# A change to a kernel

A Trainium2 kernel in Tile for eight cores. Each change is traced through the code before it is run; then its result is given, and at the end why.

## The inputs

From the reference program:

~~~python
D_MODEL = 1024
BATCH = 1
SEQ = 512
DEPTH = 2
CTX_LEN = 256
GRID_W = 64
ROPE_THETA = 10000.0
RMS_EPS = 1e-6
QBLK = 128
NEG_INF = -1e30
N_BRANCH = 3
MLA_HEADS = 8
MLA_NOPE = 64
MLA_ROPE = 32
MLA_V = 64
MLA_Q_RANK = 384
MLA_KV_RANK = 256
MLA_WIDTH = MLA_HEADS * MLA_V
MLA_SCALE = (MLA_NOPE + MLA_ROPE) ** -0.5
SWA_HEADS = 8
SWA_KV_HEADS = 2
SWA_GROUP = SWA_HEADS // SWA_KV_HEADS
SWA_HEAD_DIM = 64
SWA_WIDTH = SWA_HEADS * SWA_HEAD_DIM
SWA_KV_WIDTH = SWA_KV_HEADS * SWA_HEAD_DIM
WINDOW = 128
SWA_BAND = QBLK + 2 * WINDOW
SWA_SCALE = SWA_HEAD_DIM ** -0.5
AX_HEADS = 8
AX_KV_HEADS = 2
AX_GROUP = AX_HEADS // AX_KV_HEADS
AX_HEAD_DIM = 64
AX_WIDTH = AX_HEADS * AX_HEAD_DIM
AX_KV_WIDTH = AX_KV_HEADS * AX_HEAD_DIM
AX_SCALE = AX_HEAD_DIM ** -0.5
KV_SPLITS = (MLA_KV_RANK, MLA_ROPE, SWA_KV_WIDTH, SWA_KV_WIDTH, AX_KV_WIDTH, AX_KV_WIDTH)
Q_SPLITS = (MLA_Q_RANK, SWA_WIDTH, AX_WIDTH, MLA_WIDTH, SWA_WIDTH, AX_WIDTH, N_BRANCH * D_MODEL)
def setup_float32(seed: int = 0) -> dict:
    key = jax.random.key(0)
    ks = jax.random.split(key, 20)
    D = D_MODEL
    f32 = jnp.float32
    def nrm(k, shape, scale):
        return jax.random.normal(k, shape, f32) * scale
    return {
        'x': nrm(ks[0], (BATCH, SEQ, D), 1.0),
        'c': nrm(ks[1], (BATCH, D), 1.0),
        'ctx': nrm(ks[2], (BATCH, CTX_LEN, D), 1.0),
        'c_ctx': nrm(ks[3], (D,), 1.0),
        'ada_w': nrm(ks[4], (DEPTH, D, 3 * D), 0.5 * D ** -0.5),
        'ada_b': nrm(ks[5], (DEPTH, 3 * D), 0.02),
        'norm_w': 1.0 + nrm(ks[6], (DEPTH, D), 0.1),
        'w_in': nrm(ks[7], (DEPTH, D, IN_WIDTH), D ** -0.5),
        'mla_q_norm': 1.0 + nrm(ks[8], (DEPTH, MLA_Q_RANK), 0.1),
        'mla_w_uq': nrm(ks[9], (DEPTH, MLA_Q_RANK, MLA_HEADS * (MLA_NOPE + MLA_ROPE)), MLA_Q_RANK ** -0.5),
        'mla_kv_norm': 1.0 + nrm(ks[10], (DEPTH, MLA_KV_RANK), 0.1),
        'mla_w_ukv': nrm(ks[11], (DEPTH, MLA_KV_RANK, MLA_HEADS * (MLA_NOPE + MLA_V)), MLA_KV_RANK ** -0.5),
        'swa_sink': nrm(ks[12], (DEPTH, SWA_HEADS), 0.5),
        'ax_q_norm': 1.0 + nrm(ks[13], (DEPTH, AX_HEAD_DIM), 0.1),
        'ax_k_norm': 1.0 + nrm(ks[14], (DEPTH, AX_HEAD_DIM), 0.1),
        'w_o_mla': nrm(ks[15], (DEPTH, MLA_WIDTH, D), MLA_WIDTH ** -0.5),
        'w_o_swa': nrm(ks[16], (DEPTH, SWA_WIDTH, D), SWA_WIDTH ** -0.5),
        'w_o_ax': nrm(ks[17], (DEPTH, AX_WIDTH, D), AX_WIDTH ** -0.5),
        'w_out': nrm(ks[18], (DEPTH, D, D), D ** -0.5),
        'final_norm_w': 1.0 + nrm(ks[19], (D,), 0.1),
    }
def setup_float32(seed=0):
    import zlib
    import numpy as np
    out = dict(_drawn_inputs(seed))
    spreads = {}
    factors = {'ctx': 4.329,
     'ada_b': 7.68,
     'norm_w': 6.974,
     'mla_q_norm': 8.0,
     'mla_w_uq': 4.461,
     'mla_kv_norm': 8.0,
     'swa_sink': 8.0,
     'ax_q_norm': 8.0,
     'ax_k_norm': 8.0}
    for name, (base, spread) in spreads.items():
        noise = np.random.default_rng([zlib.crc32(name.encode()), seed]).standard_normal(out[name].shape)
        drawn = base * np.exp(spread * noise) if base else spread * noise
        out[name] = jnp.asarray(drawn.astype(out[name].dtype))
    for name, factor in factors.items():
        out[name] = (out[name] * factor).astype(out[name].dtype)
    return out
def setup_inputs():
    return {k: jnp.asarray(v).astype(jnp.bfloat16) for k, v in setup_float32(0).items()}
~~~

## The kernel

This version passes the check below. Parts that the changes do not touch are left out, as marked.

~~~python
import numpy as np
from concourse import mybir
import concourse.bass as bass
F32 = mybir.dt.float32
F16 = mybir.dt.float16
BF = mybir.dt.bfloat16
F32R = mybir.dt.float32r
AF = mybir.ActivationFunctionType
OP = mybir.AluOpType
AX = mybir.AxisListType
RG = [list(range(8))]
EPS = 1e-6
MLA_SCALE = 96 ** -0.5
def input_shard_spec():
    return {"ada_w": (None, None, ("core_a", "core_b", "hbm"))}
def _rope_cols(t, valid):
    row, col = t // 64, t % 64
    def tab(d):
        f = 10000.0 ** (-np.arange(0, d, 2, dtype=np.float32) / np.float32(d))
        f = f.astype(np.float32)
        ar = row[:, None].astype(np.float32) * f
        ac = col[:, None].astype(np.float32) * f
        cos = np.concatenate([np.cos(ar), np.cos(ar), np.cos(ac), np.cos(ac)], 1)
        sin = np.concatenate([-np.sin(ar), np.sin(ar), -np.sin(ac), np.sin(ac)], 1)
        cos = np.where(valid[:, None], cos, 1.0)
        sin = np.where(valid[:, None], sin, 0.0)
        return cos, sin
    c64, s64 = tab(32)
    c32, s32 = tab(16)
    return np.concatenate([c64, s64, c32, s32], 1).astype(np.float32)
def _tables():
    own = np.zeros((8, 96, 192), np.float32)
    for r in range(8):
        loc = np.arange(96)
        t = 128 * (loc % 6) + 16 * r + loc // 6
        valid = t < 512
        own[r] = _rope_cols(np.where(valid, t, 0), valid)
    tt = np.arange(512)
    qt = _rope_cols(tt, tt < 512).reshape(4, 128, 192).transpose(1, 0, 2).copy()
    import ml_dtypes
    i = np.arange(128)
    ident = np.eye(128, dtype=np.float32)
    low = np.where(i[None, :] < i[:, None], -1e30, 0.0).astype(np.float32)
    up = np.where(i[None, :] > i[:, None], -1e30, 0.0).astype(np.float32)
    cb = np.concatenate([ident, low, up], 1).astype(ml_dtypes.bfloat16)
    return own, qt, cb, ident.astype(np.float16), ident
def kernel(tc, ins, outs):
    nc = tc.nc
    V, S, P, G = nc.vector, nc.scalar, nc.tensor, nc.gpsimd
    pid = nc.sync.partition_id()
    own_np, qt_np, cb_np, i16_np, i32_np = _tables()
    own_d = nc.inline_tensor(own_np, name="rope_own")
    qt_d = nc.inline_tensor(qt_np, name="rope_q")
    cb_d = nc.inline_tensor(cb_np, name="const_bf")
    i16_d = nc.inline_tensor(i16_np, name="const_id16")
    i32_d = nc.inline_tensor(i32_np, name="const_id32")
    import contextlib
    es = contextlib.ExitStack()
    with es:
        sb = es.enter_context(tc.sbuf_pool(name="sb", bufs=1))
        tmp = es.enter_context(tc.sbuf_pool(name="tmp", bufs=2))
        ppA = es.enter_context(tc.psum_pool(name="ppA", bufs=2))
        ppZ = es.enter_context(tc.psum_pool(name="ppZ", bufs=2))
        ppB = es.enter_context(tc.psum_pool(name="ppB", bufs=2))
        def psA(shape=(128, 512), dt=F32):
            return ppA.tile(list(shape), dt, tag="a", name="pa")
        def psZ(shape, dt=F32):
            return ppZ.tile(list(shape), dt, tag="z", name="pz")
        def psB(shape=(128, 2, 512), dt=F32):
            return ppB.tile(list(shape), dt, tag="b", name="pb")
        def mm(out, lhsT, rhs, start, stop):
            P.matmul(out, lhsT, rhs, start=start, stop=stop, skip_group_check=True)
        def dma(out, in_):
            nc.sync.dma_start(out=out, in_=in_)
        def adma(out, in_):
            nc.scalar.dma_start(out=out, in_=in_)
        ET = mybir.EngineType
        es.enter_context(tc.manual_schedule(engines={ET.DVE, ET.SP, ET.PE}))
        vecc = sb.tile([16, 128], BF, name="vecc")
        vec = sb.tile([64, 128], BF, name="vec")
        cb = sb.tile([128, 384], BF, name="cb")
        identb, mlow, mup = cb[:, 0:128], cb[:, 128:256], cb[:, 256:384]
        ada = [sb.tile([128, 8, 384], BF, name="ada0", tag="ada"), None]
        xs = sb.tile([96, 1024], BF, name="xs", tag="xs")
        xv = ins["x"][0].rearrange("(q r p) d -> r q p d", q=4, r=8, p=16)
        cv = ins["ctx"][0].rearrange("(q r p) d -> r q p d", q=2, r=8, p=16)
        id16 = sb.tile([128, 128], F16, name="id16")
        adw0 = ins["ada_w"][0].rearrange("(k p) c -> p k c", p=128)
        dma(ada[0][:, 0:4], adw0[:, 0:4])
        adma(vecc[0:8], ins["c"][0].rearrange("(j p) -> j p", p=128))
        adma(vecc[8:16], ins["c_ctx"].rearrange("(j p) -> j p", p=128))
        adma(cb[:], cb_d[:, :])
        pidA = nc.scalar.partition_id()
        for q in range(4):
            (adma if q < 2 else dma)(xs[16 * q:16 * q + 16], xv[bass.ds(pidA if q < 2 else pid, 1), q].rearrange("o p d -> (o p) d"))
        for q in range(2):
            (adma if q < 1 else dma)(xs[64 + 16 * q:80 + 16 * q], cv[bass.ds(pidA if q < 1 else pid, 1), q].rearrange("o p d -> (o p) d"))
        dma(ada[0][:, 4:8], adw0[:, 4:8])
        dma(vec[0:48], ins["ada_b"].rearrange("l (j p) -> (l j) p", p=128))
        dma(vec[48:64], ins["norm_w"].rearrange("l (j p) -> (l j) p", p=128))
        W = {}
        def gate(dst, src):
            V.tensor_copy(dst, src)
        def load_tok(l, ks, g=None):
            if ks[0] == 0:
                W["tok"] = sb.tile([128, 8, 1184], BF, name="wtok", tag="wtok")
            wv = ins["w_in"][l].rearrange("(k p) c -> p k c", p=128)
            for k in ks:
                if g is not None:
                    gate(W["tok"][0:1, k, 0:1], g)
                dma(W["tok"][:, k:k + 2, :], wv[:, k:k + 2, 0:1184])
        def load_cols(l, key, width, parts, g=None):
            if key not in W or W[key][0] != l:
                W[key] = (l, sb.tile([128, 8, width], BF, name="w" + key))
            t = W[key][1]
            wv = ins["w_in"][l].rearrange("(k p) c -> p k c", p=128)
            for o, c0, wd in parts:
                if g is not None:
                    gate(t[0:1, 0, o:o + 1], g)
                dma(t[:, :, o:o + wd], wv[:, :, bass.ds(pid * wd + c0, wd)])
        QP = ((0, 1184, 64), (64, 1696, 64))
        ZP = ((128, 2208, 64), (192, 2720, 64), (256, 3232, 64))
        GP = ((0, 3744, 128), (128, 4768, 128), (256, 5792, 128))
        def load_small(l):
            W["uq"] = sb.tile([128, 3, 96], BF, name="wuq")
            dma(W["uq"][:], ins["mla_w_uq"][l].rearrange("(k p) c -> p k c", p=128)[:, :, bass.ds(pid * 96, 96)])
            W["ukv"] = sb.tile([128, 2, 128], BF, name="wukv")
            dma(W["ukv"][:], ins["mla_w_ukv"][l].rearrange("(k p) c -> p k c", p=128)[:, :, bass.ds(pid * 128, 128)])
            W["sink"] = sb.tile([128, 1], BF, name="wsink")
            dma(W["sink"][:], ins["swa_sink"][l:l + 1, bass.ds(pid, 1)].partition_broadcast(128).rearrange("p o c -> p (o c)"))
        def load_norms(l):
            W["na"] = sb.tile([128, 128], BF, name="wna")
            dma(W["na"][:, 0:64], ins["ax_q_norm"][l:l + 1, :].partition_broadcast(128).rearrange("p o c -> p (o c)"))
            dma(W["na"][:, 64:128], ins["ax_k_norm"][l:l + 1, :].partition_broadcast(128).rearrange("p o c -> p (o c)"))
            W["nc"] = sb.tile([96, 640], BF, name="wnc")
            dma(W["nc"][:, 0:384], ins["mla_q_norm"][l:l + 1, :].partition_broadcast(96).rearrange("p o c -> p (o c)"))
            dma(W["nc"][:, 384:640], ins["mla_kv_norm"][l:l + 1, :].partition_broadcast(96).rearrange("p o c -> p (o c)"))
        def load_o(l):
            W["o"] = sb.tile([128, 3, 4, 1024], BF, name="wo", tag="wo")
            G.tensor_copy(W["o"][64:65, 2, 0, 0:1], kB["m"][64:65, 0, 0:1])
            for b, nm in ((2, "w_o_ax"), (1, "w_o_swa"), (0, "w_o_mla")):
                dma(W["o"][:, b], ins[nm][l].rearrange("(k p) c -> p k c", p=128))
        def load_out(l):
            W["out"] = sb.tile([128, 8, 1024], BF, name="wout", tag="wout")
            wv = ins["w_out"][l].rearrange("(k p) c -> p k c", p=128)
            for k in range(0, 8, 4):
                dma(W["out"][:, k:k + 4, :], wv[:, k:k + 4, :])
        load_tok(0, (0, 2))
        qtab = sb.tile([128, 4, 192], F32, name="qtab")
        qtab = sb.tile([128, 4, 192], F32, name="qtab")
        rown = sb.tile([96, 192], F32, name="rown")
        eps = sb.tile([128, 1], F32, name="eps")
        G.memset(eps[:], EPS)
        ones_r = sb.tile([128, 128], F32R, name="ones_r")
        G.memset(ones_r[:].bitcast(F32), 1.0)
        vx = {}
        for b in "msa":
            vx[b] = sb.tile([128, 6, 65], F16, name="vx" + b)
            G.memset(vx[b][:, :, 64:65], 2.0)
        kB = {}
        for b, kk in (("m", 96), ("s", 64), ("a", 64)):
            kB[b] = sb.tile([kk + 1, 8, 96], F16, name="kBx" + b)
            G.memset(kB[b][kk:kk + 1], 1.0)
        dumm = sb.tile([128, 1], F32, name="dumm")
        S.activation(dumm[:], eps[:], AF.Tanh)
        def warm(n):
            pw = psZ((128, 384))
            for _ in range(n):
                mm(pw[:], identb, cb[:], True, True)
        def table(fn, src):
            S.activation(dumm[0:src.shape[0]], src, fn, scale=0.0, bias=eps[0:src.shape[0]])
        pv = psA((128, 16), BF)
        P.transpose(pv[:], vecc[:, :], identb[0:16, 0:16])
        vc = sb.tile([128, 16], F32, name="vc")
        V.tensor_copy(vc[:], pv[:])
        th = tmp.tile([128, 16], F32, name="th")
        S.activation(th[:], vc[:], AF.Tanh, scale=0.5)
        table(AF.Sqrt, th[:, 0:1])
        sc2 = tmp.tile([128, 16], F32, name="sc2")
        V.scalar_tensor_tensor(sc2[:], th[:], 1.0, vc[:], OP.add, OP.mult)
        V.tensor_scalar_mul(sc2[:], sc2[:], 0.5)
        cs = sb.tile([128, 8, 4], F16, name="cs")
        scv = sc2[:].rearrange("p (t j) -> p j t", t=2)
        V.tensor_copy(cs[:, :, 0:2], scv)
        V.tensor_tensor(cs[:, :, 2:4], scv, cs[:, :, 0:2], OP.subtract)
        vt = sb.tile([128, 64], F32, name="vt")
        def mods(l):
            pm = psA((128, 3, 4))
            for i in range(3):
                for k in range(8):
                    mm(pm[:, i, :], ada[l][:, k, 128 * i:128 * i + 128], cs[:, k, :], k == 0, k == 7)
            mlo = tmp.tile([128, 3, 2], F32, name="mlo")
            V.tensor_copy(mlo[:], pm[:, :, 2:4])
            msrc = sb.tile([128, 3, 2], F32, name=f"msrc{l}")
            V.tensor_tensor(msrc[:], pm[:, :, 0:2], mlo[:], OP.add)
            mall = sb.tile([128, 8, 6], F32, name=f"mall{l}")
            return msrc, (mall[:], msrc[:].rearrange("p a b -> p (a b)"), "repeat", "R p f -> S p R f", {})
        def mods_end(l, item):
            mv = item[0].rearrange("p r (i g) -> p (r i) g", g=2)
            bias = vt[:, 24 * l:24 + 24 * l]
            nw = vt[:, 48 + 8 * l:56 + 8 * l]
            M = sb.tile([128, 24, 2], F32, name=f"M{l}")
            V.tensor_tensor(M[:], mv, bias.unsqueeze(2).to_broadcast([128, 24, 2]), OP.add)
            V.scalar_tensor_tensor(M[:, 8:16, :], M[:, 8:16, :], 1.0, nw.unsqueeze(2).to_broadcast([128, 8, 2]), OP.add, OP.mult)
            V.tensor_scalar_mul(M[:, 16:24, :], M[:, 16:24, :], 0.5)
            ME = sb.tile([128, 24, 6], F32, name=f"ME{l}")
            V.tensor_copy(ME[:, :, 0:4], M[:, :, 0:1].to_broadcast([128, 24, 4]))
            V.tensor_copy(ME[:, :, 4:6], M[:, :, 1:2].to_broadcast([128, 24, 2]))
            return ME
        def xchg(*groups):
            outs_ = [it[0] for g in groups for it in g]
            with tc.collective(replica_groups=RG, shared_outs=outs_, sems=len(groups)) as cc:
                incs = []
                for sem, items in zip(cc.sems, groups):
                    incs.append(0)
                    for dst, src, kind, pat, sizes in items:
                        incs[-1] += cc.remote_dma_broadcast_einops(dst, src, remote_sem=sem, sizes=sizes, **{kind: pat})
                for sem, inc, items in zip(cc.sems, incs, groups):
                    cc.wait_inc(sem, inc, acquire=[it[0] for it in items])
        xT0 = []
        for hf in range(2):
            px = psA((128, 4, 96), BF)
            for j in range(4):
                P.transpose(px[:, j, :], xs[:, 512 * hf + 128 * j:512 * hf + 128 * j + 128], identb[0:96, 0:96])
            xt_ = sb.tile([128, 4, 96], F32, name=f"xT0{hf}", tag=f"xT0{hf}")
            V.tensor_copy(xt_[:].rearrange("d j (p q) -> d j q p", q=6), px[:].rearrange("d j (q p) -> d j q p", q=6))
            xT0.append(xt_)
        M = [None, None]
        cosq = sb.tile([128, 6, 2, 64], F32, name="cosq")
        sinq = sb.tile([128, 4, 2, 64], F32, name="sinq")
        kc = sb.tile([96, 4, 64], F32, name="kc")
        ks_ = sb.tile([96, 4, 64], F32, name="ks")
        rqm = qtab[:, :, 128:192]
        def swp(ap):
            return ap.rearrange("p (a s d) -> p a s d", a=2, s=2)
        def tables(l):
            na = W["na"]
            wk = na[0:96, 64:128]
            if l == 0:
                V.tensor_copy(kc[:, 0:2], rown[:, 0:64].unsqueeze(1).to_broadcast([96, 2, 64]))
                V.tensor_copy(ks_[:, 0:2], rown[:, 64:128].unsqueeze(1).to_broadcast([96, 2, 64]))
            V.tensor_tensor(kc[:, 2, :], rown[:, 0:64], wk, OP.mult)
            for s in range(2):
                V.tensor_tensor(swp(ks_[:, 2, :])[:, :, s], swp(rown[:, 64:128])[:, :, s], swp(wk)[:, :, 1 - s], OP.mult)
            V.tensor_copy(kc[:, 3, :], kc[:, 2, :])
            V.tensor_copy(ks_[:, 3, :], ks_[:, 2, :])
# ... lines 247 to 250 left out
                V.tensor_copy(sinq[:, :, 0], qtab[:, :, 64:128])
                G.memset(cosq[:, 4:6, 0], 1.0)
                V.tensor_copy(cosq[:, 4:6, 1], wq.unsqueeze(1).to_broadcast([128, 2, 64]))
            V.tensor_tensor(cosq[:, 0:4, 1], qtab[:, :, 0:64], wq.unsqueeze(1).to_broadcast([128, 4, 64]), OP.mult)
            for a in range(2):
                for s in range(2):
                    o0, i0 = 32 * a + 16 * s, 32 * a + 16 * (1 - s)
                    V.tensor_tensor(sinq[:, :, 1, o0:o0 + 16], qtab[:, :, 64 + o0:80 + o0],
                                    wq[:, i0:i0 + 16].unsqueeze(1).to_broadcast([128, 4, 16]), OP.mult)
        def blk(ap):
            return ap.rearrange("p r (t q) -> p (r t) q", q=6)
        A2A = "R p S f -> S p R f"
        A2AV = "R (p q) S f -> S (R p) q f"
        A2AT = "R (S p) q d -> S (q p) R d"
        wi = {"m": 0, "s": 1, "a": 2}
        def start0():
            msrc, mit = mods(0)
            load_tok(0, (4, 6), msrc[0:1, 0, 0:1])
            dma(id16[:], i16_d[:, :])
            dma(rown[:], own_d[bass.ds(pid, 1)].rearrange("o p d -> (o p) d"))
            load_norms(0)
            load_cols(0, "qz", 320, QP)
            dma(qtab[:], qt_d[:, :, :])
            load_small(0)
            xchg([mit])
            pv2 = psA((128, 64), BF)
            P.transpose(pv2[:], vec[:, :], identb[0:64, 0:64])
            V.tensor_copy(vt[:], pv2[:])
            return mit
        def layer(l, xT):
            hl = l == 0
            nparts = 2 if hl else 1
            nT = 96 if l == 0 else 64
            nj = 6 if l == 0 else 4
            nq = 768 if l == 0 else 512
            jgroups = ((0, 4), (4, 2)) if nj == 6 else ((0, 4),)
            M_ = M[1]
            pr = psA((128, 96))
            for hf in range(2):
                sq = tmp.tile([128, 4, 96], F32R, name=f"sq{hf}", tag=f"t3b{hf}", bufs=1)
                S.activation(sq[:], xT[hf][:], AF.Square)
                for j in range(4):
                    mm(pr[:], ones_r[:], sq[:, j, :], (hf == 0) and (j == 0), (hf == 1) and (j == 3))
            if hl:
                mit0 = start0()
            warm(14)
            rs = tmp.tile([128, 96], F32, name="rs", bufs=1)
            S.activation(rs[:], pr[:], AF.Sqrt, scale=1.0 / 1024, bias=eps[:])
            V.reciprocal(rs[:], rs[:])
            h = tmp.tile([128, 8, 96], F32, name="h", tag="t3a", bufs=1)
            hh = sb.tile([128, 8, 96], F16, name="hh")
            if hl:
                hlo = sb.tile([128, 8, 96], F16, name="hlo", tag="hlo")
            def q4(t, hf):
                return t[:, 4 * hf:4 * hf + 4, :]
            def pq(ap):
                return ap.rearrange("d j (p q) -> d j p q", q=6)
            def mb(o, hf):
                return M_[:, o + 4 * hf:o + 4 * hf + 4, :].unsqueeze(2).to_broadcast([128, 4, 16, 6])
            rsb = rs[:].unsqueeze(1).to_broadcast([128, 4, 96])
            for hf in range(2):
                if hl:
                    V.tensor_tensor(q4(h, hf), xT[hf][:], rsb, OP.mult)
                else:
                    V.tensor_tensor(pq(q4(h, hf)), pq(xT[hf][:]), mb(8, hf), OP.mult)
            if hl:
                M_ = M[0] = mods_end(0, mit0)
            for hf in range(2):
                if hl:
                    V.tensor_tensor(pq(q4(h, hf)), pq(q4(h, hf)), mb(8, hf), OP.mult)
                else:
                    V.tensor_tensor(q4(h, hf), q4(h, hf), rsb, OP.mult)
                V.tensor_tensor(pq(q4(hh, hf)), pq(q4(h, hf)), mb(0, hf), OP.add)
            Hh = sb.tile([128, 8, 8, 96], F16, name="Hh")
            xi = [[(Hh[:], hh[:], "repeat", "R p k t -> S p k R t", {})]]
            if hl:
                for hf in range(2):
                    V.tensor_tensor(pq(q4(h, hf)), pq(q4(h, hf)), mb(0, hf), OP.add)
                    V.tensor_tensor(q4(hlo, hf), q4(h, hf), q4(hh, hf), OP.subtract)
                Hl = sb.tile([128, 8, 8, 96], F16, name="Hl", tag="wo")
                xi.append([(Hl[:], hlo[:], "repeat", "R p k t -> S p k R t", {})])
            xchg(*xi)
            if hl:
                tables(0)
                load_cols(0, "qz", 320, ZP, hlo[0:1, 0, 0:1])
            wt = W["tok"]
            pts = []
            segs = ((416, 800), (0, 416), (800, 1184))
            def tokseg(n, part):
                a, b = segs[n]
                if part == 0:
                    pts.append((psB if n < 2 else psA)((96, b - a)))
                    for k in range(8):
                        mm(pts[n][:], hh[:, k, :], wt[:, k, a:b], k == 0, (k == 7) and not hl)
                elif hl:
                    o = pts[n][:]
                    if a == 416:
                        o, a, b = pts[n][:, 128:256], 544, 672
                    for k in range(8):
                        mm(o, hlo[:, k, :], wt[:, k, a:b], False, k == 7)
            tokseg(0, 0)
            tokseg(1, 0)
            tokseg(0, 1)
            tokseg(1, 1)
            tokseg(2, 0)
            svp, akp, avp = pts[0][:, 0:128], pts[0][:, 128:256], pts[0][:, 256:384]
            ckv, kr, skp = pts[1][:, 0:256], pts[1][:, 256:288], pts[1][:, 288:416]
            ss = tmp.tile([96, 2], F32, name="ss")
            ssc = tmp.tile([96, 2], F32, name="ssc")
            junk = tmp.tile([96, 384], F32, name="junk", tag="junk", bufs=1)
            for g in range(2):
                S.activation(junk[:, 0:64], akp[:, 64 * g:64 * g + 64], AF.Square, accum_out=ss[:, g:g + 1])
            S.activation(ss[:], ss[:], AF.Sqrt, scale=1.0 / 64, bias=eps[0:96])
            V.reciprocal(ss[:], ss[:])
            kBs = sb.tile([64, 2, 8, 96], F16, name="kBs", tag="kBs")
            if hl:
                kAs = sb.tile([128, 2, 8, 96], F16, name="kAs", tag="gsrc")
            vsrc = {}
            def heads(t, b):
                return t[:, b].rearrange("p (g s) t -> p g s t", g=2)
            def kchain(b, src):
                bi = "sa".index(b)
                s3 = src.rearrange("p (g d) -> p g d", g=2)
                Kr = tmp.tile([96, 2, 64], F32, name="Kr", bufs=1)
                Kt = tmp.tile([96, 2, 64], F32, name="Kt", bufs=1)
# ... lines 376 to 384 left out
                if hl:
                    K3 = tmp.tile([96, 2, 3, 64], F16, name="K3", tag="K3" + b, bufs=1)
# ... lines 387 to 389 left out
                K1 = tmp.tile([96, 2, 64], F16, name="K1", tag="K3" + b, bufs=1)
                S.copy(K1[:], Kr[:])
                return K1
            def kcopy(b, K3):
                bi = "sa".index(b)
                if hl:
                    pk = ppZ.tile([128, 4, 96], F16, tag="z", name="pk")
# ... lines 397 to 402 left out
                else:
                    pk = ppZ.tile([64, 2, 96], F16, tag="z", name="pk")
# ... lines 405 to 409 left out
            for b, src in (("a", avp), ("s", svp)):
                vsrc[b] = sb.tile([96, 2, 4, 64], F16, name="v" + b)
# ... lines 412 to 420 left out
            def tokj(Ht, j, k):
                return blk(Ht[:, k])[:, :, j]
            pq_ = psB((128, 2, 4, 128))
            def qproj(Ht):
                for j in range(nj):
                    for k in range(8):
                        mm(pq_[:, j // 4, j % 4, :], tokj(Ht, j, k), wh[:, k, 0:128],
                           (k == 0) and Ht is Hh and j % 4 == 0, (k == 7) and (Ht is not Hh or not hl))
            qproj(Hh)
            if hl:
                qproj(Hl)
            q32 = tmp.tile([128, nj, 2, 64], F32, name="q32", tag="q32", bufs=1)
            for j0, n in jgroups:
                S.copy(q32[:, j0:j0 + n].rearrange("p j b d -> p j (b d)"), pq_[:, j0 // 4, 0:n])
            zt = sb.tile([128, 6, 192], F32, name="zt")
            tz = sb.tile([128, 6, 192], F16, name="tzz")
            def zproj(j):
                pz = psZ((128, 2, 192))
                for jj in range(2):
                    for k in range(8):
                        mm(pz[:, jj, :], tokj(Hh, j + jj, k), wh[:, k, 128:320], k == 0, k == 7)
                S.copy(zt[:, j:j + 2, :], pz[:])
            gsrc = sb.tile([128, 8, 3, nT], F16, name="gsrc", tag="gsrc")
            gd = sb.tile([128, 8, 3, nT], F16, name="gd")
            fillq = []
            inatt = [False]
            def fill(n):
                for _ in range(n):
                    if fillq:
                        fillq.pop(0)()
# ... lines 451 to 453 left out
                def unit(k0):
                    if k0 == 0:
                        st["p"] = (psA if inatt[0] else psZ)((128, 384 if nT == 96 else 512))
                    for k in range(k0, k0 + 2):
                        rhs = Hh[:, k, 4 * hf:4 * hf + 4, :] if nT == 96 else blk(Hh[:, k])[:, :, 0:4]
                        mm(st["p"][:], W["g"][1][:, k, c0:c0 + 128], rhs, k == 0, k == 7)
                    if k0 == 6:
                        src = st["p"][:].rearrange("p (r t) -> p r t", t=nT)
                        if nT == 96:
                            S.activation(gsrc[:, 4 * hf:4 * hf + 4, b, :], src, AF.Tanh, scale=0.5)
                        else:
                            S.activation(gsrc[:, :, b, :], src, AF.Tanh, scale=0.5)
# ... lines 466 to 469 left out
            KR = tmp.tile([96, 2, 32], F32, name="KR", bufs=1)
# ... lines 471 to 474 left out
            KRh = tmp.tile([96, nparts, 32], F16, name="KRh", bufs=1)
# ... lines 476 to 484 left out
            rsc = tmp.tile([96, 2], F32, name="rsc")
            V.reciprocal(rsc[:], ssc[:])
            cn = tmp.tile([96, 640], F32, name="cn", tag="t3c", bufs=1)
            V.scalar_tensor_tensor(cn[:, 384:640], ckv, rsc[:, 1:2], W["nc"][:, 384:640], OP.mult, OP.mult)
            V.scalar_tensor_tensor(cn[:, 0:384], cq, rsc[:, 0:1], W["nc"][:, 0:384], OP.mult, OP.mult)
            cn16 = tmp.tile([96, nparts, 640], F16, name="cn16", tag="t3d", bufs=1)
# ... lines 491 to 493 left out
            csrc = sb.tile([128, nparts * 5, 96], F16, name="csrc")
            if not hl:
                zproj(0)
            for i in range(nparts):
# ... lines 498 to 506 left out
            krs = sb.tile([64, 96], F16, name="krs")
            S.copy(krs[0:32 * nparts, :], pkr[0:32 * nparts, :])
            C = sb.tile([128, nparts * 5, 8, 96], F16, name="C", tag="wout")
            kmh = sb.tile([96, 8, 96], F16, name="kmh")
            gr = {"a": [], "s": []}
            kA = {}
            for b in "as":
                bi = "sa".index(b)
                if hl:
                    kA[b] = sb.tile([128, 8, 96], F16, name="kA_" + b)
                    gr[b].append((kA[b][:], kAs[:, bi], "rearrange", A2A, {}))
                gr[b].append((kB[b][0:64], kBs[:, bi], "rearrange", A2A, {}))
            gv_ = [(vx[b][:, :, 0:64], vsrc[b][:].rearrange("p g s d -> p (g s) d"), "rearrange", A2AV, {"q": 6}) for b in "as"]
            g2 = [(C[:], csrc[:], "repeat", "R p k t -> S p k R t", {})]
            if hl:
                g2.append((kmh[64:96], krs[0:32], "repeat", "R p f -> S p R f", {}))
                g2.append((kB["m"][64:96], krs[32:64], "repeat", "R p f -> S p R f", {}))
            else:
                g2.append((kB["m"][64:96], krs[0:32], "repeat", "R p f -> S p R f", {}))
            xchg(gr["a"] + gr["s"], gv_ + g2)
            for j in range(0 if hl else 2, nj, 2):
                zproj(j)
            qsq = tmp.tile([128, nj, 64], F32, name="qsq", tag="junk", bufs=1)
            V.tensor_tensor(qsq[:], q32[:, :, 1, :], q32[:, :, 1, :], OP.mult)
            qss = tmp.tile([128, nj], F32, name="qss")
            V.tensor_reduce(qss[:], qsq[:], AX.X, OP.add)
            qrt = tmp.tile([128, nj], F32, name="qrt")
            S.activation(qrt[:], qss[:], AF.Sqrt, scale=1.0 / 64, bias=eps[:])
            table(AF.Tanh, qrt[:, 0:1])
            qrs = tmp.tile([128, nj], F32, name="qrs")
            qt = tmp.tile([128, 512], F32, name="qt", tag="t3c", bufs=1)
            qf = q32[:, 0:4].rearrange("p j b d -> p (j b d)")
            qv = qf.rearrange("p (n s d) -> p n s d", s=2, d=16)
            tv = qt[:].rearrange("p (n s d) -> p n s d", s=2, d=16)
            sv4 = sinq[:].rearrange("p j b d -> p (j b d)").rearrange("p (n s d) -> p n s d", s=2, d=16)
            for s in range(2):
                V.tensor_tensor(tv[:, :, s, :], qv[:, :, 1 - s, :], sv4[:, :, s, :], OP.mult)
            V.tensor_tensor(q32[:].rearrange("p j b d -> p (j b d)"), q32[:].rearrange("p j b d -> p (j b d)"),
                            cosq[:, 0:nj].rearrange("p j b d -> p (j b d)"), OP.mult)
            V.tensor_tensor(qf, qf, qt[:], OP.add)
            V.reciprocal(qrs[:], qrt[:])
            V.tensor_tensor(q32[:, :, 1, :], q32[:, :, 1, :], qrs[:].unsqueeze(2).to_broadcast([128, nj, 64]), OP.mult)
            QS = tmp.tile([128, nj, 2, nparts, 64], F16, name="QS", bufs=1)
            qA, qB = {}, {}
            def qfin(b):
                bi = "sa".index(b)
                S.activation(QS[:, :, bi, 0, :], q32[:, :, bi], AF.Copy, scale=0.125)
                if hl:
                    V.scalar_tensor_tensor(QS[:, :, bi, 1, :], q32[:, :, bi], 0.125, QS[:, :, bi, 0, :], OP.mult, OP.subtract)
            def qtr(b):
                bi = "sa".index(b)
                if hl:
                    qA[b] = sb.tile([128, nq], F16, name="qA" + b)
                qB[b] = sb.tile([65, 768], F16, name="qB" + b)
                for j0, n in jgroups:
                    c0 = 128 * j0
                    pp = psA((64 * nparts, 128 * n), F16)
                    for jj in range(n):
                        P.transpose(pp[:, 128 * jj:128 * jj + 128], QS[:, j0 + jj, bi].rearrange("p h d -> p (h d)"), id16[:, :])
                    if hl:
                        V.tensor_copy(qA[b][:, c0:c0 + 128 * n], pp[:])
                    S.copy(qB[b][0:64, c0:c0 + 128 * n], pp[0:64, :])
            sinkf = tmp.tile([128, 2], F32, name="sinkf")
            V.tensor_copy(sinkf[:, 0:1], W["sink"][:])
            V.tensor_scalar_mul(sinkf[:, 1:2], sinkf[:, 0:1], -1.0)
            er = tmp.tile([128, 6], F32, name="er")
            kdim = {"m": 96, "s": 64, "a": 64}
            NM = {}
            def maxunits(b):
                kk = kdim[b]
                if not hl:
                    mq, mk = qB[b][0:kk, :], kB[b][0:kk]
                elif b == "m":
                    mq, mk = qB["m"][0:96, :], kmh[:]
                else:
                    mq, mk = qA[b][:, :], kA[b][:]
                band = b == "s"
                nm = tmp.tile([128, 6], F32, name="nm")
                mkb = blk(mk)
                def unit(j):
                    qj = mq[:, 128 * j:128 * j + 128]
                    if j >= 4:
                        pp = psA((128, 2, 256))
                        for jj in range(2):
                            mm(pp[:, jj], mq[:, 128 * (4 + jj):128 * (5 + jj)], mkb[:, :, 4:6], True, True)
                        V.tensor_reduce(nm[:, 4:6], pp[:], AX.X, OP.max, negate=True)
                    elif not band:
                        pp = psB((128, 2, 512))
                        for hf in range(2):
                            mm(pp[:, hf, 0:384], qj, mk[:, 4 * hf:4 * hf + 4, :], True, True)
                        V.tensor_reduce(nm[:, j:j + 1], pp[:, :, 0:384], AX.XY, OP.max, negate=True)
                    else:
                        lo, hi = max(j - 1, 0), min(j + 2, 4)
                        nb = 128 * (hi - lo)
                        pp = psB((128, 1024))
                        mm(pp[:, 0:nb].rearrange("p (b n) -> p b n", n=128), qj,
                           mkb[:, :, lo:hi].rearrange("p n b -> p b n"), True, False)
                        for kb, msk in ((j - 1, mlow), (j + 1, mup)):
                            if lo <= kb < hi:
                                mm(pp[:, 128 * (kb - lo):128 * (kb - lo) + 128], identb, msk, False, False)
                        for cc_ in range(2):
                            mm(pp[:, nb + 128 * cc_:nb + 128 * cc_ + 128], qj, mkb[:, :, 4 + cc_], nb + 128 * cc_ == 512, True)
                        V.tensor_reduce(nm[:, j:j + 1], pp[:, 0:nb + 256], AX.X, OP.max, negate=True)
                def last():
                    nm16 = tmp.tile([128, 6], F16, name="nm16", tag="nm16" + b)
                    NM[b] = nm16
                    if band:
                        V.tensor_scalar(nm16[:, 0:nj], nm[:, 0:nj], sinkf[:, 1:2], None, OP.min)
                        S.activation(er[:, 0:nj], nm16[:, 0:nj], AF.Exp, bias=sinkf[:, 0:1])
                    else:
                        V.tensor_copy(nm16[:, 0:nj], nm[:, 0:nj])
                us = [lambda j=j: unit(j) for j in ((0, 1, 2, 3, 4) if nj == 6 else range(4))]
                return us + [last]
            def row(b):
                kk = kdim[b]
                nm16 = NM[b]
                for j0, n in jgroups:
                    pr_ = psA((1, 128 * n))
                    for jj in range(n):
                        mm(pr_[:, 128 * jj:128 * jj + 128], nm16[:, j0 + jj:j0 + jj + 1], id16[:, :], True, True)
                    (V.tensor_copy if j0 else S.copy)(qB[b][kk:kk + 1, 128 * j0:128 * (j0 + n)], pr_[:])
            def ctok(j, k):
                return blk(C[:, k])[:, :, j]
            m32 = tmp.tile([128, nj, 96], F32, name="m32", tag="t3a", bufs=1)
            def uq():
                for j0, n in jgroups:
                    pm_ = psA((128, n, 96))
                    for j in range(n):
                        for i in range(nparts):
                            for k in range(3):
                                mm(pm_[:, j, :], ctok(j0 + j, 5 * i + k), W["uq"][:, k, :], (i == 0) and (k == 0), (k == 2) and (i == nparts - 1))
                    S.copy(m32[:, j0:j0 + n], pm_[:])
            QM = tmp.tile([128, nj, nparts, 96], F16, name="QM", tag="t3d", bufs=1)
            qB["m"] = sb.tile([97, 768], F16, name="qBm")
            if hl:
                qml = sb.tile([96, nq], F16, name="qml", tag="hlo")
            def mchain():
                mt = tmp.tile([128, 4, 32], F32, name="mt", bufs=1)
                mr = m32[:, 0:4, 64:96]
                for a in range(2):
                    for s in range(2):
                        i0, o0 = 16 * a + 8 * (1 - s), 16 * a + 8 * s
                        V.tensor_tensor(mt[:, :, o0:o0 + 8], mr[:, :, i0:i0 + 8], rqm[:, :, 32 + o0:40 + o0], OP.mult)
                V.tensor_tensor(mr, mr, rqm[:, :, 0:32], OP.mult)
                V.tensor_tensor(mr, mr, mt[:], OP.add)
                S.activation(QM[:, :, 0, :], m32[:], AF.Copy, scale=MLA_SCALE)
                if hl:
                    V.scalar_tensor_tensor(QM[:, :, 1, :], m32[:], MLA_SCALE, QM[:, :, 0, :], OP.mult, OP.subtract)
            def mtr():
                for j0, n in jgroups:
                    c0 = 128 * j0
                    for i in range(nparts):
                        pp = psA((96, 128 * n), F16)
                        for jj in range(n):
                            P.transpose(pp[:, 128 * jj:128 * jj + 128], QM[:, j0 + jj, i, :], id16[:, :])
                        if i == 0:
                            S.copy(qB["m"][0:96, c0:c0 + 128 * n], pp[:])
                        else:
                            V.tensor_copy(qml[:, c0:c0 + 128 * n], pp[:])
            def ukv():
                for hf in range(2):
                    pk_ = psZ((64, 384))
                    for i in range(nparts):
                        for k in range(2):
                            mm(pk_[:], W["ukv"][:, k, 0:64], C[:, 5 * i + 3 + k, 4 * hf:4 * hf + 4, :],
                               (i == 0) and (k == 0), (k == 1) and (i == nparts - 1))
                    src = pk_[:].rearrange("p (r t) -> p r t", r=4)
                    r4 = slice(4 * hf, 4 * hf + 4)
                    if hl:
                        S.copy(kmh[0:64, r4], src)
                        V.tensor_tensor(kB["m"][0:64, r4], src, kmh[0:64, r4], OP.subtract)
                    else:
                        S.copy(kB["m"][0:64, r4], src)
                pvm = psA((128, 6, 64))
                for c in range(6):
                    for k in range(2):
                        mm(pvm[:, c, :], ctok(c, 3 + k), W["ukv"][:, k, 64:128], k == 0, k == 1)
                S.copy(vx["m"][:, :, 0:64], pvm[:])
            OZ, OT = {}, {}
            def zst(b):
                zi = 64 * wi[b]
                V.scalar_tensor_tensor(zt[:, 0:nj, zi:zi + 64], tz[:, 0:nj, zi:zi + 64], 1.0,
                                       zt[:, 0:nj, zi:zi + 64], OP.add, OP.mult)
            def attend(b, side=(), hooks={}):
                side = list(side)
                fill(len(fillq) % 4)
                inatt[0] = True
                if not hl:
                    passes = [(kB[b][:], qB[b][:])]
                elif b == "m":
                    passes = [(kmh[:], qB["m"][0:96, :]), (kmh[:], qml[:, :]), (kB["m"][:], qB["m"][:])]
                else:
                    passes = [(kA[b][:], qA[b][:, :]), (kB[b][:], qB[b][:])]
                band = b == "s"
                PT = tmp.tile([128, 6, 512], F16, name="PT", tag="PT")
                po = psA((128, nj, 65))
                first = True
                def pv(j, c, lhsT, stop):
                    nonlocal first
                    mm(po[:, j, :], lhsT, vx[b][:, c, :], first, stop)
                    first = False
                def rng(c):
                    return (max(c - 1, 0), min(c + 2, 4)) if band and c < 4 else (0, 4)
                def st(c):
                    lo, hi = rng(c)
                    w = 128 * (hi - lo)
                    sc = psZ((128, w))
                    for pi, (kt_, qt_) in enumerate(passes):
                        mm(sc[:], blk(kt_)[:, :, c], qt_[:, 128 * lo:128 * hi], pi == 0, pi == len(passes) - 1)
                    if band and c < 4:
                        for qb_, msk in ((c + 1, mup), (c - 1, mlow)):
                            if lo <= qb_ < hi:
                                mm(sc[:, 128 * (qb_ - lo):128 * (qb_ - lo) + 128], identb, msk, False, True)
                    S.activation(PT[:, c, 0:w], sc[:], AF.Exp)
                def pvs(c):
                    lo, hi = rng(c)
                    for j in range(lo, hi):
                        pv(j, c, PT[:, c, 128 * (j - lo):128 * (j - lo) + 128], False)
                steps = [lambda c=c: st(c) for c in (4, 5, 0, 1, 2, 3)]
                after = [lambda c=c: pvs(c) for c in (4, 5, 0, 1, 2, 3)]
                if nj == 6:
                    def stc():
                        sc = psZ((128, 2, 256))
                        for c in range(2):
                            for pi, (kt_, qt_) in enumerate(passes):
                                mm(sc[:, c, :], blk(kt_)[:, :, 4 + c], qt_[:, 512:768], pi == 0, pi == len(passes) - 1)
                        S.activation(PTc[:], sc[:], AF.Exp)
                    def pvc():
                        for c in range(2):
                            for j in range(2):
                                pv(4 + j, 4 + c, PTc[:, c, 128 * j:128 * j + 128], False)
                    PTc = tmp.tile([128, 2, 256], F16, name="PTc", bufs=1)
# ... lines 739 to 755 left out
                den = tmp.tile([128, 6], F32, name="den")
# ... lines 757 to 762 left out
                on = tmp.tile([128, nj, 64], F32, name="on", tag="tz")
                V.tensor_tensor(on[:], po[:, :, 0:64], den[:, 0:nj].unsqueeze(2).to_broadcast([128, nj, 64]), OP.mult)
                osrc = sb.tile([128, nj, 64], F16, name="osrc" + b)
                V.tensor_tensor(osrc[:], on[:], zt[:, 0:nj, zi:zi + 64], OP.mult)
                OT[b] = sb.tile([nT, 8, 64], F16, name="OT" + b)
                return (OT[b][:], osrc[:], "rearrange", A2AT, {"p": 16})
            yacc = [tmp.tile([128, 4, nT], F32, name=f"yacc{hf}", tag=f"t3b{hf}", bufs=1) for hf in range(2)]
            y16 = [sb.tile([128, 4, nT], F16, name=f"y16{hf}") for hf in range(2)]
            def otr(b):
                pO = psA((128, 4, nT), F16)
                for kc_ in range(4):
                    P.transpose(pO[:, kc_, :], OT[b][:, 2 * kc_:2 * kc_ + 2, :].rearrange("t r d -> t (r d)"), id16[0:nT, 0:nT])
                OZ[b] = sb.tile([128, 4, nT], F16, name="OZ" + b)
                S.copy(OZ[b][:].rearrange("f k (p q) -> f k q p", q=nj), pO[:].rearrange("f k (q p) -> f k q p", q=nj))
            def finish(b, n_):
                if b == "m":
                    table(AF.Sqrt, OZ[b][:, 0, 0:1])
                for hf in range(2):
# ... lines 781 to 788 left out
                    else:
                        t_ = tmp.tile([128, 4, nT], F32, name="ty", tag="tz")
# ... lines 791 to 793 left out
            if hl:
                ada[1] = sb.tile([128, 8, 384], BF, name="ada1", tag="ada")
                dma(ada[1][:], ins["ada_w"][1].rearrange("(k p) c -> p k c", p=128))
                load_tok(1, (0, 2, 4, 6))
            qfin("a")
            if not hl:
                fill(6)
            qtr("a")
# ... lines 802 to 836 left out
            def mid():
                zst("m")
                if hl:
                    tables(1)
                    qtables(1)
            def mid2():
                otr("s")
                if hl:
                    M[1] = mods_end(1, mit1)
# ... lines 846 to 862 left out
            for hf in range(2):
                pp = pw_[hf]
                xt_ = sb.tile([128, 4, nT], F32, name=f"xT{l + 1}{hf}", tag=f"xT{(l + 1) % 2}{hf}")
# ... lines 866 to 875 left out
        id32 = sb.tile([128, 128], F32, name="id32")
        dma(id32[:], i32_d[:, :])
        x2 = layer(1, x1)
        fnw = sb.tile([64, 1024], BF, name="fnw", tag="kBs")
        dma(fnw[:], ins["final_norm_w"][:].unsqueeze(0).partition_broadcast(64).rearrange("p o c -> p (o c)"))
        fs = tmp.tile([64, 2], F32, name="fs")
        fj = tmp.tile([64, 1024], F32, name="fj", tag="PT")
        pfs = []
        for hf in range(2):
# ... lines 885 to 889 left out
        fr = tmp.tile([64, 1], F32, name="fr")
# ... lines 891 to 895 left out
        for hf in range(2):
            cs_ = slice(512 * hf, 512 * hf + 512)
            fo = sb.tile([64, 512], BF, name=f"fo{hf}", tag=("hh", "hlo")[hf])
            V.scalar_tensor_tensor(fo[:], pfs[hf][:], fr[:], fnw[:, cs_], OP.mult, OP.mult)
            fall = sb.tile([64, 8, 512], BF, name=f"fall{hf}", tag=("wtok", "wout")[hf])
# ... lines 901 to 903 left out
        for hf in range(2):
# ... lines 905 to 908 left out
~~~

## The check

Each version is built for the chip and then run in the instruction-level simulator with its race detector on. The run must end, and the outputs must be finite and agree with the reference within bounds. A version can fail by a data race, a semaphore race, a deadlock, NaN or inf, wrong values, a read of memory that it has not written, or a refusal by the build. The simulator fills memory that was never written with NaN and refuses most reads of bytes that still belong to an earlier tile. Tile gives a tile its slot at its first write; tiles of one tag take their slots in the order in which the code first writes them, while other ready work may be reordered; a deadlock over slots is found when the kernel is built. The race detector takes semaphore waits and drains, with what follows from them, as order. Queue order serves between TensorE's matmuls and transposes, except in the row-tile case below; on another engine it does not order a compute instruction's write after an earlier compute instruction's read, whatever the distance. It also counts as data races, when nothing orders them, two engines on one PSUM bank and 32-partition quadrant, reads included; two matmuls from different row tiles of one tiling mode into one bank and quadrant; and two Pool instructions in which different Q7 cores both read or both write the same 16 partitions, the cores being counted from each operand's start partition. A wait on an engine's compute instruction covers its earlier compute instructions. Most reads of SBUF or PSUM bytes last written under another tensor's name are refused, padding included.

## Change 1, to the kernel above

~~~diff
--- before.py
+++ after.py
@@ -86,16 +86,13 @@
         cv = ins["ctx"][0].rearrange("(q r p) d -> r q p d", q=2, r=8, p=16)
         id16 = sb.tile([128, 128], F16, name="id16")
         adw0 = ins["ada_w"][0].rearrange("(k p) c -> p k c", p=128)
-        dma(ada[0][:, 0:4], adw0[:, 0:4])
+        dma(xs[0:64].rearrange("(q p) d -> q p d", p=16), xv[bass.ds(pid, 1)].rearrange("o q p d -> (o q) p d"))
+        dma(xs[64:96].rearrange("(q p) d -> q p d", p=16), cv[bass.ds(pid, 1)].rearrange("o q p d -> (o q) p d"))
         adma(vecc[0:8], ins["c"][0].rearrange("(j p) -> j p", p=128))
         adma(vecc[8:16], ins["c_ctx"].rearrange("(j p) -> j p", p=128))
         adma(cb[:], cb_d[:, :])
-        pidA = nc.scalar.partition_id()
-        for q in range(4):
-            (adma if q < 2 else dma)(xs[16 * q:16 * q + 16], xv[bass.ds(pidA if q < 2 else pid, 1), q].rearrange("o p d -> (o p) d"))
-        for q in range(2):
-            (adma if q < 1 else dma)(xs[64 + 16 * q:80 + 16 * q], cv[bass.ds(pidA if q < 1 else pid, 1), q].rearrange("o p d -> (o p) d"))
-        dma(ada[0][:, 4:8], adw0[:, 4:8])
+        for k in (0, 4):
+            adma(ada[0][:, k:k + 4], adw0[:, k:k + 4])
         dma(vec[0:48], ins["ada_b"].rearrange("l (j p) -> (l j) p", p=128))
         dma(vec[48:64], ins["norm_w"].rearrange("l (j p) -> (l j) p", p=128))
         W = {}
@@ -159,7 +156,9 @@
             G.memset(vx[b][:, :, 64:65], 2.0)
         kB = {}
         for b, kk in (("m", 96), ("s", 64), ("a", 64)):
-            kB[b] = sb.tile([kk + 1, 8, 96], F16, name="kBx" + b)
+            kB[b] = sb.tile([128 if kk == 64 else kk + 1, 8, 96], F16, name="kBx" + b)
+            if kk == 64:
+                G.memset(kB[b][kk:], 0.0)
             G.memset(kB[b][kk:kk + 1], 1.0)
         dumm = sb.tile([128, 1], F32, name="dumm")
         S.activation(dumm[:], eps[:], AF.Tanh)
@@ -320,12 +319,14 @@
                     V.tensor_tensor(pq(q4(h, hf)), pq(q4(h, hf)), mb(8, hf), OP.mult)
                 else:
                     V.tensor_tensor(q4(h, hf), q4(h, hf), rsb, OP.mult)
+            for hf in range(2):
                 V.tensor_tensor(pq(q4(hh, hf)), pq(q4(h, hf)), mb(0, hf), OP.add)
             Hh = sb.tile([128, 8, 8, 96], F16, name="Hh")
             xi = [[(Hh[:], hh[:], "repeat", "R p k t -> S p k R t", {})]]
             if hl:
                 for hf in range(2):
                     V.tensor_tensor(pq(q4(h, hf)), pq(q4(h, hf)), mb(0, hf), OP.add)
+                for hf in range(2):
                     V.tensor_tensor(q4(hlo, hf), q4(h, hf), q4(hh, hf), OP.subtract)
                 Hl = sb.tile([128, 8, 8, 96], F16, name="Hl", tag="wo")
                 xi.append([(Hl[:], hlo[:], "repeat", "R p k t -> S p k R t", {})])
@@ -557,7 +558,9 @@
                 bi = "sa".index(b)
                 if hl:
                     qA[b] = sb.tile([128, nq], F16, name="qA" + b)
-                qB[b] = sb.tile([65, 768], F16, name="qB" + b)
+                qB[b] = sb.tile([128, 768], F16, name="qB" + b)
+                if not hl:
+                    G.memset(qB[b][64:128, 0:nq], 0.0)
                 for j0, n in jgroups:
                     c0 = 128 * j0
                     pp = psA((64 * nparts, 128 * n), F16)
@@ -575,7 +578,7 @@
             def maxunits(b):
                 kk = kdim[b]
                 if not hl:
-                    mq, mk = qB[b][0:kk, :], kB[b][0:kk]
+                    mq, mk = (qB[b][:, :], kB[b][:]) if kk == 64 else (qB[b][0:kk, :], kB[b][0:kk])
                 elif b == "m":
                     mq, mk = qB["m"][0:96, :], kmh[:]
                 else:
@@ -696,7 +699,7 @@
                 elif b == "m":
                     passes = [(kmh[:], qB["m"][0:96, :]), (kmh[:], qml[:, :]), (kB["m"][:], qB["m"][:])]
                 else:
-                    passes = [(kA[b][:], qA[b][:, :]), (kB[b][:], qB[b][:])]
+                    passes = [(kA[b][:], qA[b][:, :]), (kB[b][0:65], qB[b][0:65, :])]
                 band = b == "s"
                 PT = tmp.tile([128, 6, 512], F16, name="PT", tag="PT")
                 po = psA((128, nj, 65))
~~~

### Trace

1. Inventory, in diff order.
   - Start loads: six per-`q` DMAs into `xs`, split over SP and ACT with `pidA`, become two SP DMAs through `xs[0:64].rearrange("(q p) d -> q p d", p=16)` and the `xs[64:96]` twin. `ada[0]` moves from SP to ACT in two halves.
   - `kB["s"]` and `kB["a"]` grow from 65 to 128 partitions; one Pool memset of 0.0 over partitions 64 to 127 precedes the 1.0 memset of row 64.
   - The `hh` adds, and the `h`/`hlo` pairs, are regrouped into separate `hf` loops.
   - `qB[b]` for s and a grows to 128 partitions; layer 1 adds a Pool memset of `[64:128, 0:nq]`.
   - `maxunits` in layer 1 uses all 128 rows for s and a.
   - `attend` in layer 0 slices `kB[b][0:65]` and `qB[b][0:65, :]`.

2. Start loads, source side. `xv` has axes r, q, p, d with sizes 8, 4, 16, 1024. `xv[bass.ds(pid, 1)]` has shape [1, 4, 16, 1024], and grouping `(o q)` gives [4, 16, 1024]. `cv` gives [2, 16, 1024]. The destinations have shapes [4, 16, 1024] and [2, 16, 1024], so shapes match, and the intended row of xs is 16q + p, as in the removed `xs[16 * q:16 * q + 16]`.

3. Start loads, destination side. `xs` is `[96, 1024]` BF, so one row is 2048 bytes in a partition. The view `(q p) d -> q p d` has dim 0 q (step 16 partitions, count 4), dim 1 p (step 1 partition, count 16), dim 2 d (step 1, count 1024). Does a later dim reach other partitions? The Trainium skill's DMA page states that an SBUF-side DMA pattern whose non-leading dim steps whole partitions builds and runs but mis-addresses: the partition comes from dim 0 only and later steps are applied inside that partition's row. Dim 1 here is such a dim. The destination is not walked through a shape register; only the DRAM source has the register offset.

4. Run by that rule. For q = 0, p = 0 the row lands in partition 0 at offset 0 of xs, correctly. For q = 0, p = 1 it lands in partition 0, 2048 bytes past the start, past the whole row of `xs`. For q = 0, p = 15 it lands 30720 bytes past the start, still in partition 0. For q = 3, p = 15 the same happens in partition 48. The ctx load does likewise in partitions 64 and 80. So partitions 0, 16, 32, 48, 64 and 80 of xs are right, and the other 90 are never written.

5. Could the pair (q, p) collapse into one dim of 64 partitions? Steps 16 rows and 1 row with counts 4 and 16 are mergeable in flat indexing. On the source, q steps 131072 elements and p steps 1024, so source dims q and p do not merge. No printed line merges the destination. The code asks explicitly for three dims, so this does not close the suspicion; it leaves uncertainty about how the access is lowered.

6. First reader of those bytes: `P.transpose(px[:, j, :], xs[:, 512 * hf + 128 * j:...], identb[0:96, 0:96])` reads all 96 partitions of `xs`, first at hf = 0, j = 0. Nothing else printed writes `xs`. Under the rule of step 3 this is a read of memory never written, and meanwhile up to 30 KiB after `xs` in six partitions is overwritten.

7. `ada[0]` on ACT: the two halves `0:4` and `4:8` cover all of k = 0 to 7 before `mods(0)` reads them; Tile orders those reads after both DMAs. Removing `pidA` takes no printed use with it. `vecc` and `cb` loads are unchanged in content.

8. `kB` memsets: `G.memset(kB[b][kk:], 0.0)` with kk = 64 covers partitions 64 to 127, then `kB[b][64:65]` gets 1.0. Could the order flip, or different Q7 cores write one 16-partition group? The two overlap in one tile, so Tile orders them as written. Both operands start at partition 64, so the core counted from the start partition is the same for row 64. Rows 65 to 127 stay 0 for the whole kernel; the exchanges write only `kB[b][0:64]`.

9. Regrouped adds: `hh` for both halves is read from `h` before `h` is altered in place by the later `mb(0, hf)` add; then `hlo` = `h` - `hh`. Per half the order of values is the same as before. The shapes are unchanged.

10. `qB` in layer 0: rows 65 to 127 are unwritten. Is any read? `passes` now slices `qB[b][0:65, :]` and `kB[b][0:65]`, and `maxunits` uses `qA`/`kA` in layer 0. The slice closes it.

11. `qB` in layer 1: nq = 512, so the memset covers columns 0 to 511 of rows 64 to 127. `qtr` writes rows 0 to 63, columns 0 to 511 through `jgroups = ((0, 4),)`. In `maxunits`, j runs 0 to 3 and `128 * j:128 * j + 128` ends at 512. Would row 64 spoil the maxima? `kB` row 64 is 1.0 and `qB` row 64 is 0.0 until `row(b)` writes it; `row` needs `NM[b]`, which `last` creates after the units. The product adds 0, and rows 65 to 127 add 0 × 0. Tile orders the row write after those reads.

12. `attend` in layer 1 reads `kB[b][:]` and `qB[b][:]` over 128 rows: row 64 gives 1.0 × nm16, the rest add zero. Columns stop at 128 × 4 = 512. The mask matmuls with `identb` also span 128 rows, so no row-tile mix arises in those banks. Partition growth costs no bytes per partition, since the free sizes stay 8 × 96 and 768 F16.

13. Weighing. Every hunk but the first closes on a printed line. The first puts a partition step in the second dim of an SBUF DMA destination, which the stated rule turns into writes along one partition, on every schedule. The first thing met would be the transposes reading unwritten partitions of `xs`. The doubt is whether the contiguous pair is lowered as one partition dim, in which case all else holds and the version passes. The forecast is a refused read of unwritten memory.

Verdict before the run: it reads memory that it has not written, or goes out of bounds (chance of passing: 42 in 100).

### Result

The version read memory that it had not written, or went out of bounds.

~~~text
concourse.bass_interp.WorkerFailure: Worker process crashed during simulation: 1 (exit code 1), 3 (exit code 1), 4 (exit code 1), 5 (exit code 1), 7 (exit code 1)
Worker 1 raised ValueError: xs_117: access pattern [[16384, 4], [1, 16384]] at element offset 0, with 2-byte elements, spans bytes [0, 32768) of each partition, counted from the tensor's first byte there, but the tensor's bytes there are [0, 2048). On trn2 a run past the end does not wrap into the next partition: it lands on whatever is allocated after the tensor in the same one. Keep the access inside the tensor, or allocate one tensor that covers the whole range
(The other workers' errors are in this exception's `raised`, and on stderr.)
~~~

## Trying a fix

Steps 3 and 4 found it: for `xs_117` the message gives `[[16384, 4], [1, 16384]]`, q in dim 0 and p and d joined in one 32768-byte run against a 2048-byte row. The repair needs p as dim 0, for x and ctx alike, still on SP.

~~~diff
--- before.py
+++ after.py
@@ -87,6 +87,8 @@
         id16 = sb.tile([128, 128], F16, name="id16")
         adw0 = ins["ada_w"][0].rearrange("(k p) c -> p k c", p=128)
-        dma(xs[0:64].rearrange("(q p) d -> q p d", p=16), xv[bass.ds(pid, 1)].rearrange("o q p d -> (o q) p d"))
-        dma(xs[64:96].rearrange("(q p) d -> q p d", p=16), cv[bass.ds(pid, 1)].rearrange("o q p d -> (o q) p d"))
+        for q in range(4):
+            dma(xs[16 * q:16 * q + 16], xv[bass.ds(pid, 1), q].rearrange("o p d -> (o p) d"))
+        for q in range(2):
+            dma(xs[64 + 16 * q:80 + 16 * q], cv[bass.ds(pid, 1), q].rearrange("o p d -> (o p) d"))
         adma(vecc[0:8], ins["c"][0].rearrange("(j p) -> j p", p=128))
         adma(vecc[8:16], ins["c_ctx"].rearrange("(j p) -> j p", p=128))
~~~

Each DMA now names 16 partitions in dim 0 and one 1024-element row, and the six cover partitions 0 to 95 before the transposes. The form is that of the passing kernel, and `ada[0]` stays on ACT. The remaining risk is a fault the crash hid: the Pool memset of `qB` in layer 1, or the 128-row reads of `kB`. Steps 8, 11 and 12 close both on printed lines, so a pass is likely. Chance of passing: 87 in 100.

The patched version passed the check.

The run confirms the cause and that the remaining hunks pass together with the six loads; no run tested the `kB`, `qB` or `ada[0]` hunks alone, and the patched version was not run on a chip. The patch cures the fault for x and ctx alike. It gives up the merging into two DMAs, but keeps all six on SP and `ada[0]` on ACT.

## Why change 1 failed

The deciding rule comes from the Trainium skill's DMA page: on the SBUF side the partition comes from dim 0 alone, and a later step runs inside that partition's row. Before the change, `xs[16 * q:16 * q + 16]` kept `q` in the slice, so dim 0 was the partition. By that page a chip would be harmed: the DMA overwrites what is allocated after `xs` and leaves 90 of its 96 rows unwritten.

The trace in hindsight. The verdict was right. Steps 3 and 4 decided it. Step 13 is false about what is met first: "The first thing met would be the transposes reading unwritten partitions of `xs`". The DMA's own access pattern is refused for running past the tensor's bytes before any transpose reads, so the half of the verdict that came true is the one about bounds. The doubt of step 5, whether q and p are lowered as one partition dim, is settled: they are not. The other hunks stand unchanged in the patched version, which passed. The deciding steps rested on no left-out line.

To carry over. When several SBUF DMAs are merged into one through a rearranged view, check that only dim 0 steps partitions; a later dim that does runs along one partition past the tensor's row, unless the DMA walks its destination through a shape register.
